# A change to a kernel

A Trainium2 kernel in raw Bass. Each change is traced through the code before it is run; then its result is given, and at the end why.

## The inputs

From the reference program:

~~~python
D_MODEL = 1024
BATCH = 1
SEQ = 256
DEPTH = 1
CHUNK = 64
ATT_HEADS = 8
HEAD_DIM = 64
ATT_WIDTH = ATT_HEADS * HEAD_DIM
LRU_WIDTH = D_MODEL - ATT_WIDTH
LRU_BLOCKS = 8
LRU_BLOCK_DIM = LRU_WIDTH // LRU_BLOCKS
CONV_WIDTH = 4
LRU_C = 8.0
Q_BLOCK = 128
N_GROUPS = 4
EXPERTS_PER_GROUP = 8
TOP_K_INNER = 2
D_EXPERT = 256
RMS_EPS = 1e-6
IN_SIZES = (ATT_WIDTH, ATT_WIDTH, ATT_WIDTH, ATT_HEADS, LRU_WIDTH, LRU_WIDTH)
IN_COLS = sum(IN_SIZES)
DEPTH_2 = 4
N_MIXERS = 3
D_FF = 2816
NORM_EPS = 1e-6
HALF_STEP = 0.5
ML_HEADS = 4
ML_DQK = D_MODEL // 8
ML_DV = D_MODEL // 4
ML_CHUNK = 64
ML_CONV = 4
ML_GATE_CAP = 15.0
ML_IN = 2 * ML_HEADS * ML_DQK + 2 * ML_HEADS * ML_DV + 2 * ML_HEADS
RW_HEAD = 64
RW_HEADS = D_MODEL // RW_HEAD
RW_LORA_W = 64
RW_LORA_A = 64
RW_LORA_G = 128
RW_LN_EPS = 64e-5
RT_HEADS = 4
RT_DK = D_MODEL // RT_HEADS
RT_DV = 2 * RT_DK
RT_CHUNK = 128
RT_ROPE_BASE = 10000.0
RT_IN = 2 * RT_HEADS * RT_DK + 2 * RT_HEADS * RT_DV
F32 = jnp.float32
def setup_inputs(seed=0):
    out = dict(first_inputs(seed))
    for name, value in second_inputs(seed + 1).items():
        if name != "x":
            out[name + "_2"] = value
    return out
def setup_inputs(seed=0):
    import zlib
    import numpy as np
    out = dict(_drawn_inputs(seed))
    spreads = {}
    factors = {'b_a': 8.0, 'b_x': 4.278, 'b_group': 2.821}
    for name, (base, spread) in spreads.items():
        noise = np.random.default_rng([zlib.crc32(name.encode()), seed]).standard_normal(out[name].shape)
        drawn = base * np.exp(spread * noise) if base else spread * noise
        out[name] = jnp.asarray(drawn.astype(out[name].dtype))
    for name, factor in factors.items():
        out[name] = (out[name] * factor).astype(out[name].dtype)
    return out
~~~

## The kernel

This version passes the check below. Parts that the changes do not touch are left out, as marked.

~~~python
from contextlib import ExitStack
import concourse.bass as bass
import numpy as np
from concourse import mybir
F32, F32R, I32 = mybir.dt.float32, mybir.dt.float32r, mybir.dt.int32
ACT, ALU = mybir.ActivationFunctionType, mybir.AluOpType
AX = mybir.AxisListType.X
P, T, D = 128, 256, 1024
KT, TT = D // P, T // P
RING, BANKS = 3, 4
PW = 256
EPS = 1e-6
# ... lines 13 to 16 left out
GROUPS, PER_GROUP = 4, 8
EXPERTS = GROUPS * PER_GROUP
D_FF, DEPTH_2 = 2816, 4
FF_UNITS = D_FF // PW
ML_HEADS, ML_DK, ML_DV = 4, 128, 256
RT_HEADS, RT_DK, RT_DV = 4, 256, 512
RW_HEADS, RW_N, RW_CHUNK = 16, 64, 64
# ... lines 24 to 31 left out
VEC_TILES = -(-VEC_ROWS // P)
# ... lines 33 to 74 left out
class Counts:
# ... lines 76 to 80 left out
        self.norms = 0
        self.lows = 0
        self.x_stats = 0
        self.sums = 0
        self.adds = 0
        self.gain = 0
        self.hi = 0
        self.hidden = 0
        self.end = "load"
        self.times = 1.0
        self.late = []
    @property
    def quarter(self):
        return 4 * self.x if self.end in ("plain", "norm") else 4 * (self.x - 1)
    def crossed(self):
        if self.end in ("plain", "norm"):
            self.x += 1
            self.sums += 1
        if self.end == "norm":
            self.adds += 1
            self.gain += 1
# ... lines 102 to 108 stand in the diff
        self.end, self.times, self.late = kind, times, [self.p - 2, self.p - 1]
    def units(self, n):
        self.p += 3 * n
        self.n += 2 * n
# ... lines 113 to 115 left out
def block_kernel(nc, d, out, consts, decays):
    ctx = ExitStack()
    with ctx:
        def sem(name):
            return ctx.enter_context(nc.semaphore(name))
# ... lines 121 to 127 left out
        X = sb("X", [P, TT, D])
        act_at = top[0]
        act_hi = sb("act_hi", [P, KT, T], F32R)
        act_lo = sb("act_lo", [P, KT, T], F32R)
# ... lines 132 to 137 left out
        gain = sb("gain", [P, D])
        vecs = sb("vecs", [P, VEC_TILES * P])
# ... lines 140 to 146 left out
        rstd = sb("rstd", [P, 4])
# ... lines 148 to 150 left out
        scratch = sb("scratch", [P, TT, D])
        silu_out = sb("silu_out", [P, 2, 2 * T])
        gated = sb("gated", [P, 2, 2 * T])
        diag = gated[:, 0, 0:TT * P].rearrange("p (t c) -> p t c", t=TT)
# ... lines 155 to 164 left out
        bank = [ctx.enter_context(nc.psum_tensor(f"bank{i}", [P, 512], F32)) for i in range(BANKS)]
        acc = [ctx.enter_context(nc.psum_tensor(f"acc{i}", [P, 512], F32)) for i in range(BANKS)]
# ... lines 167 to 170 left out
        evacuated = [sem(f"evacuated{i}") for i in range(BANKS)]
        acc_done = sem("acc_done")
        acc_scaled = sem("acc_scaled")
        acc_summed = sem("acc_summed")
        acc_rstd = sem("acc_rstd")
        x_loaded = sem("x_loaded")
        x_quarter = sem("x_quarter")
        x_summed_act, x_summed_dve = sem("x_summed_act"), sem("x_summed_dve")
        x_rstd = sem("x_rstd")
# ... lines 180 to 186 stand in the diff
        weighted = sem("weighted")
        small_loaded = sem("small_loaded")
        consts_loaded = sem("consts_loaded")
        setup_pe, setup_dve, setup_act = sem("setup_pe"), sem("setup_dve"), sem("setup_act")
        own_act = own_dve = own_pool = None
# ... lines 192 to 214 left out
        def col_view(slot, cols=PW, rows=P):
# ... lines 216 to 218 left out
        def act_split(act, slot, loads, used, size=KT * PW, rows=P):
            act.wait_ge(raw_loaded[slot], 16 * loads)
            if used is not None:
                act.wait_ge(tensor_done, used)
            act.activation(w_hi[0:rows, slot, 0:size], raw[0:rows, slot, 0:size], ACT.Copy).then_inc(hi_made, 1)
        def dve_split(dve, p, slot, size=KT * PW, rows=P):
            dve.wait_ge(hi_made, p + 1)
            dve.tensor_tensor(w_lo[0:rows, slot, 0:size], raw[0:rows, slot, 0:size],
                              w_hi[0:rows, slot, 0:size].bitcast(F32), ALU.subtract).then_inc(lo_made, 1)
        ODD = {}
        def loads(q):
            return q // RING + 1 - (EXPERTS if q >= MOE_PANEL + 3 * EXPERTS else 0)
# ... lines 231 to 234 left out
        def dve_ahead(dve, p):
            q = p + RING
            if q < TOTAL_PANELS:
                dve_split(dve, q, q % RING, *ODD.get(q, ()))
        def pe_result_free(pe, n):
            if n >= BANKS:
                pe.wait_ge(evacuated[n % BANKS], n // BANKS)
        def wait_evacuated(eng, n):
            eng.wait_ge(evacuated[n % BANKS], n // BANKS + 1)
# ... lines 244 to 247 left out
        def pe_columns_T(pe, b, slot, hi=act_hi, lo=act_lo, wait=None):
# ... lines 249 to 256 left out
        def pe_columns_tok(pe, b, slot, hi=act_hi, lo=act_lo):
            for t in range(TT):
                for k in range(KT):
                    w, tok = slice(k * PW, k * PW + PW), slice(t * P, t * P + P)
# ... lines 261 to 263 left out
        def pe_narrow(pe, n, a, cols):
            pe_result_free(pe, n)
            for t in range(TT):
                for k in range(KT):
                    tok = slice(t * P, t * P + P)
# ... lines 269 to 272 left out
        def pe_rows(pe, slot, k0, start, hi=mix_hi, lo=mix_lo):
            for k in range(2):
                for t in range(TT):
                    for half in range(2):
                        w, tok = slice(k * D + half * 512, k * D + half * 512 + 512), slice(t * P, t * P + P)
# ... lines 278 to 280 left out
        def pe_last_rows(pe, panels, ready):
            for t in range(TT):
                tok = slice(t * P, t * P + P)
# ... lines 284 to 286 left out
                for k in range(2):
                    for half in range(2):
                        w = slice(k * D + half * 512, k * D + half * 512 + 512)
                        last = split_product(pe, acc[2 * t + half][:, :], hi[:, k0 + k, tok], lo[:, k0 + k, tok],
# ... lines 291 to 293 left out
                slot, hi, lo, k0 = panels[1]
                if t == 0:
                    ready(1)
                for half in range(2):
                    for k in range(2):
                        w = slice(k * D + half * 512, k * D + half * 512 + 512)
# ... lines 300 to 307 stand in the diff
                columns(pe, n % BANKS, p % RING, **(more if j == 0 else {})).then_inc(tensor_done, 1)
        def wait_x(eng, c, t, half):
            if c.end == "load":
                eng.wait_ge(x_loaded, 16)
# ... lines 312 to 367 stand in the diff
                        dve.wait_ge(tensor_done, c.e)
# ... lines 369 to 408 stand in the diff
                own_pool(pool.tensor_scalar(msq[:, out:out + 1], ssq[:, a:a + 1], ssq[:, a + 1:a + 2], eps, ALU.add, ALU.add))
                pool.tensor_tensor(rstd[:, out:out + 1], msq[:, out:out + 1], exponent[:, 0:1], ALU.pow).then_inc(ready, 1)
            for t in range(TT):
                if c.end == "norm":
                    pool.wait_ge(acc_summed, 4 * c.adds + 2 * t + 2)
                    rstd_of(2 * t, t, EPS / c.times ** 2, acc_rstd)
                    if not norm:
                        continue
                pool.wait_ge(x_summed_act, 2 * c.x_stats + t + 1)
                pool.wait_ge(x_summed_dve, 2 * c.x_stats + t + 1)
                rstd_of(4 + 2 * t, 2 + t, EPS, x_rstd)
# ... lines 420 to 444 stand in the diff
                pool.wait_ge(x_quarter, 4 * c.x)
            pool.dma_start(gain[:, :], src.partition_broadcast(P)).then_inc(gain_loaded, 16)
        def loops(c, units):
            return (units - 1) // 2 - units % 2
        def sp_units(sp, c, units, gate, up, down):
            p0 = c.p
            for j, src in enumerate((gate(0), up(0))):
                sp_panel(sp, p0 + j, (p0 + j) % RING, [(col_view((p0 + j) % RING), src)])
            with sp.Fori(0, loops(c, units)) as i:
                for h in range(2):
                    for j, (src, view) in enumerate(((gate, col_view), (up, col_view), (down, row_view))):
                        off = 2 + 3 * h + j
                        u = 2 * i + h + (1 if j < 2 else 0)
                        sp_panel(sp, 6 * i + (p0 + off), (p0 + off) % RING, [(view((p0 + off) % RING), src(u))])
            tail = p0 + 2 + 6 * loops(c, units)
            for un in range(1 + 2 * loops(c, units), units):
                for j, (src, view, u) in enumerate(((gate, col_view, un), (up, col_view, un),
                                                    (down, row_view, un - 1))):
# ... lines 463 to 476 stand in the diff
            def down(p, off, i2, u_mod, start):
                pe.wait_ge(lo_made, p + 1)
                pe.wait_ge(hidden_ready, i2)
                pe_rows(pe, (p0 + off) % RING, 2 * u_mod, start).then_inc(tensor_done, 1)
            def step(i, h, start):
                off = 2 + 3 * h
                pair(6 * i + (p0 + off), off, i)
                down(6 * i + (p0 + off + 2), off + 2, 2 * i + (c.hidden + h + 1), h, start)
            pair(p0, 0, 0, first=True)
            step(0, 0, True)
            step(0, 1, False)
            with pe.Fori(1, loops(c, units)) as i:
                for h in range(2):
                    step(i, h, False)
            tail = 2 + 6 * loops(c, units)
            for un in range(1 + 2 * loops(c, units), units):
                pair(p0 + tail, tail, 0)
                if un < units - 1:
                    down(p0 + tail + 2, tail + 2, c.hidden + un, (un - 1) % 2, False)
                tail += 3
            def ready(i):
                pe.wait_ge(lo_made, p0 + tail + i)
                pe.wait_ge(hidden_ready, c.hidden + units - 1 + i)
            pe_last_rows(pe, [((p0 + tail - 1 + i) % RING, mix_hi, mix_lo, 2 * ((units + i) % 2)) for i in range(2)], ready)
        def act_units(act, c, units):
            p0, r0, e0 = c.p, c.n, c.e
            def silu(u, h, off, i):
                r = r0 + 2 * u
                act.wait_ge(tensor_done, 6 * i + (e0 + off + 1))
                act.activation(silu_out[:, h, :], bank[r % BANKS][:, :], ACT.Silu).then_inc(evacuated[r % BANKS], 1)
            def cast(u, h, i):
                r = r0 + 2 * u + 1
                act.wait_ge(evacuated[r % BANKS], i + (r // BANKS + 1))
                act.activation(mix_hi[:, 2 * h:2 * h + 2, :].rearrange("p a b -> p (a b)"), gated[:, h, :],
                               ACT.Copy).then_inc(hi_done, 1)
# ... lines 512 to 535 left out
        def dve_units(dve, c, units):
            p0, r0, hi0, e0 = c.p, c.n, c.hi, c.e
            def gate(un, h, i, off):
                r = r0 + 2 * un
                b, b2 = r % BANKS, (r + 1) % BANKS
                dve.wait_ge(evacuated[b], i + (r // BANKS + 1))
                dve.wait_ge(tensor_done, 6 * i + (e0 + off + 2))
                dve.tensor_tensor(gated[:, h, :], silu_out[:, h, :], bank[b2][:, :],
                                  ALU.mult).then_inc(evacuated[b2], 1)
            def low(h, u):
                dve.wait_ge(hi_done, u + (hi0 + 1))
                dve.tensor_tensor(mix_lo[:, 2 * h:2 * h + 2, :].rearrange("p a b -> p (a b)"), gated[:, h, :],
                                  mix_hi[:, 2 * h:2 * h + 2, :].rearrange("p a b -> p (a b)").bitcast(F32),
                                  ALU.subtract).then_inc(hidden_ready, 1)
# ... lines 550 to 583 left out
        for name, (first, rows) in VEC.items():
# ... lines 585 to 606 left out
        def act_setup(act):
            act.dma_start(X[:, :, :], d["x"][0].rearrange("(t p) c -> p t c", p=P)).then_inc(x_loaded, 16)
            act.dma_start(con[:, :], consts).then_inc(consts_loaded, 16)
            act.wait_ge(setup_dve, 2)
            for dst, src in small_loads:
                act.dma_start(dst, src).then_inc(small_loaded, 16)
            act.wait_ge(small_loaded, 16 * len(small_loads))
            act.activation(narrow_hi[:, :, :], narrow[:, :, :], ACT.Copy).then_inc(setup_act, 1)
            for p in range(RING):
                act_split(act, p, 1, None)
        def dve_setup(dve):
# ... lines 618 to 621 left out
            dve.tensor_tensor(narrow_lo[:, :, :], narrow[:, :, :], narrow_hi[:, :, :].bitcast(F32),
                              ALU.subtract).then_inc(setup_dve, 1)
            dve.wait_ge(setup_pe, 1)
            dve.tensor_copy(vecs[:, :], acc[0][:, 0:VEC_TILES * P]).then_inc(setup_dve, 1)
# ... lines 626 to 660 left out
        def pool_att(pool, c):
# ... lines 662 to 671 left out
            c.ends("plain")
        A_ORDER = [("f", 0), ("c", 0)] + [("lru", j) for j in range(4)]
        for h in range(ATT_HEADS + 2):
            if h < ATT_HEADS:
                A_ORDER.append(("scores", h))
            if 1 <= h <= ATT_HEADS:
                A_ORDER.append(("turn", h - 1))
            if h >= 2 and h % 2 == 1:
# ... lines 680 to 688 stand in the diff
            pe_project(pe, c, 4, pe_columns_T)
            c.p += 4; c.n += 4; c.e += 4
            for key, j in A_RES.items():
                kind, h = key
                n = c.n + j
                b = bank[n % BANKS]
                if kind == "f":
                    pe_narrow(pe, n, 0, 8)
                    continue
# ... lines 698 to 708 left out
                elif kind == "scores":
# ... lines 710 to 714 left out
                    for t, cols, at in ((1, T, 0), (0, P, T)):
                        dst, q = b[:, at:at + cols], qz[:, h, t * P:t * P + P]
# ... lines 717 to 723 left out
                else:
                    for h2 in range(2):
                        head = 2 * h + h2
                        wait_evacuated(pe, c.n + A_RES[("turn", head)])
                        dst = b[64 * h2:64 * h2 + 64, :]
# ... lines 729 to 746 left out
        def act_att(act, c):
# ... lines 748 to 750 left out
            for j, (part, half) in enumerate(A_PANELS):
# ... lines 752 to 768 left out
                last.then_inc(evacuated[(c.n + j) % BANKS], 1)
# ... lines 770 to 775 left out
            act.activation(lf_b[:, :, :], lf_b[:, :, :], ACT.Exp, scale=-1.0).then_inc(forget, 1)
# ... lines 777 to 781 left out
            act.activation(sp_[:, 1, :], sp_[:, 0, :], ACT.Exp, scale=-1.0).then_inc(lru_exp, 1)
# ... lines 783 to 803 left out
                    act.wait_ge(tensor_done, c.e + A_RES[("turn", h - 2)] + 1)
# ... lines 805 to 813 left out
                act.wait_ge(tensor_done, c.e + A_RES[("turn", h)] + 1)
# ... lines 815 to 828 left out
        def dve_att(dve, c):
# ... lines 830 to 890 left out
            def dve_values(pair):
                n = c.n + A_RES[("values", pair)]
                dve.wait_ge(mixed_hi, pair + 1)
                dve.tensor_tensor(mix_lo[:, pair, :], bank[n % BANKS][:, 0:T], mix_hi[:, pair, :].bitcast(F32),
                                  ALU.subtract).then_inc(evacuated[n % BANKS], 1)
            for h in range(ATT_HEADS):
# ... lines 897 to 906 left out
                for t, cols, at in ((1, T, 0), (0, P, T)):
                    p = probs[:, h % 2, at:at + cols]
                    dve.tensor_scalar(p, p, sums[:, h, t:t + 1], None, ALU.mult).then_inc(probs_scaled, 1)
# ... lines 910 to 980 left out
        def sp_moe(sp, c):
# ... lines 982 to 986 left out
            first = [sp.value_load(g_id[0:1, r:r + 1], min_val=0, max_val=GROUPS - 1) * PER_GROUP for r in range(GROUPS)]
            for (kind, u), p in MOE_PAN.items():
                at = (p - MOE_PANEL) % RAW_RING
                if p >= MOE_PANEL + RAW_RING:
                    sp.wait_ge(lo_made, p - (RAW_RING - 1))
                src = flat[kind][bass.ds(first[u // PER_GROUP] + u % PER_GROUP, 1)].rearrange("a p k c -> p (a k) c")
# ... lines 993 to 1005 stand in the diff
                return bank[N[key] % BANKS]
            def gather(r, half):
                b = result("gather", r, half)
                pe.wait_ge(take_made, r)
                for k in range(4):
                    for t in range(TT):
                        col = (4 * half + k) * P
                        last = pe.matmul(b[:, k * P:k * P + P], X[:, t, col:col + P], moe_take[:, r - 1, t, :],
# ... lines 1014 to 1046 left out
            def columns(kind, u):
# ... lines 1048 to 1050 left out
                if u < DENSE:
                    pe_columns_T(pe, N[kind, u] % BANKS, slot).then_inc(tensor_done, 1)
                    return
                r, dst = u // PER_GROUP - 1, part[u % 2][:, PW * (kind == "U"):PW * (kind == "U") + PW]
# ... lines 1055 to 1059 left out
            def turn(u):
                pe.wait_ge(product_ready, u - DENSE + 1)
                for m in range(2):
                    last = pe.transpose(part[u % 2][:, m * P:m * P + P], gated[:, u % 2, m * P:m * P + P], ident)
                last.then_inc(tensor_done, 1)
# ... lines 1065 to 1082 left out
            def scatter(r):
                for t in range(TT):
                    for half in range(2):
                        if t == 0:
                            pe.wait_ge(out_lo, 2 * (r - 1) + half + 1)
                        to, cols = moe_back[:, r - 1, t * P:t * P + P], slice(half * 512, half * 512 + 512)
                        pe.matmul(acc[2 * t + half][:, :], to, moe_xhi[:, r - 1, cols], start=False, stop=False)
                        last = pe.matmul(acc[2 * t + half][:, :], to, moe_xlo[:, r - 1, cols], start=False, stop=r == 3)
                        if r == 3:
                            last.then_inc(tensor_done if t == half == 1 else acc_done, 1)
# ... lines 1093 to 1123 left out
        def act_moe(act, c):
# ... lines 1125 to 1141 left out
            def gather(r, half):
                b = got("gather", r, half)
                for j in range(4):
                    k = 4 * half + j
                    last = act.activation(moe_xhi[:, r - 1, k * P:k * P + P], b[:, j * P:j * P + P], ACT.Copy,
                                          scale=vecs[:, g + k:g + k + 1])
# ... lines 1148 to 1206 left out
        def dve_moe(dve, c):
# ... lines 1208 to 1337 left out
            def hidden_lo(u):
                h = u % 2
                dve.wait_ge(hi_done, hi0 + u + 1)
                if u < DENSE:
                    dve.tensor_tensor(mix_lo[:, 2 * h:2 * h + 2, :].rearrange("p a b -> p (a b)"), gated[:, h, :],
                                      mix_hi[:, 2 * h:2 * h + 2, :].rearrange("p a b -> p (a b)").bitcast(F32),
                                      ALU.subtract).then_inc(hidden_ready, 1)
                else:
                    dve.tensor_tensor(mix_lo[:, 2 * h:2 * h + 2, 0:P], part[h][:, 0:2 * P].rearrange("p (a b) -> p a b", a=2),
                                      mix_hi[:, 2 * h:2 * h + 2, 0:P].bitcast(F32), ALU.subtract).then_inc(hidden_ready, 1)
            def outputs(u):
                r = u // PER_GROUP - 1
                for half in range(2):
                    cols = slice(half * 512, half * 512 + 512)
                    dve.wait_ge(out_hi, 2 * r + half + 1)
                    dve.tensor_tensor(moe_xlo[:, r, cols], outs[half][:, :], moe_xhi[:, r, cols].bitcast(F32),
                                      ALU.subtract).then_inc(out_lo, 1)
# ... lines 1355 to 1395 left out
        def dve_final(dve, c):
            dve_cross(dve, c)
            dve.wait_ge(gain_loaded, 16 * (c.gain + 1))
            for t in range(TT):
                dve.wait_ge(x_rstd, 2 * (c.x_stats - 1) + t + 1)
                for half in range(2):
                    cols = slice(half * 512, half * 512 + 512)
                    dve.scalar_tensor_tensor(X[:, t, cols], X[:, t, cols], rstd[:, 2 + t:3 + t], gain[:, cols],
                                             ALU.mult, ALU.mult).then_inc(x_quarter, 1)
            c.x += 1; c.gain += 1
        def norm_col(l, j):
            return VEC["norm_g"][0] + (l * 6 + j) * 8
        def sp_ffn(sp, c, l, half):
            gu = d["ffn_w_gu_2"][l, half].rearrange("(k p) c -> p k c", p=P)
            down = d["ffn_w_down_2"][l, half].rearrange("(u k p) c -> u p k c", p=P, k=2)
            at = lambda u, first: gu[:, :, bass.ds(u * PW + first, PW)] if not isinstance(u, int) else \
                gu[:, :, u * PW + first:u * PW + first + PW]
# ... lines 1413 to 1421 stand in the diff
            act_cross(act, c, norm_col(l, 4 * half))
            act_units(act, c, FF_UNITS)
            c.units(FF_UNITS)
            c.ends("norm", 0.5)
        def dve_ffn(dve, c, l, half):
            dve_cross(dve, c, norm_col(l, 4 * half))
            dve_units(dve, c, FF_UNITS)
            c.units(FF_UNITS)
# ... lines 1430 to 1444 left out
        def pe_out_panels(pe, c, panels, ready, src):
# ... lines 1446 to 1450 left out
            def last_ready(i):
                pe.wait_ge(lo_made, c.p + panels - 1 + i)
# ... lines 1453 to 1475 left out
            for j in range(4):
                p = c.p + 12 + j
                sp_panel(sp, p, p % RING, [(row_view(p % RING), w[j])])
# ... lines 1479 to 1487 stand in the diff
            pe_project(pe, c, 4, pe_columns_T)
            c.p += 4; c.n += 4; c.e += 4
            for key, j in ML_RES.items():
                n = c.n + j
                b = bank[n % BANKS]
                if key == "if":
                    pe_narrow(pe, n, 44 + 8 * r, 8)
                    continue
                pe_result_free(pe, n)
# ... lines 1497 to 1546 left out
            pe_out_panels(pe, c, 4, lambda j: ml_dve.wait(pe, f"low{j}", r), lambda j: (mix_hi, mix_lo, 2 * j))
            c.hi += 4
            c.ends("norm")
        def act_ml(act, c, r):
            act_cross(act, c, norm_col(3 * r, 2))
            for j in range(12):
# ... lines 1553 to 1563 left out
                last.then_inc(evacuated[n % BANKS], 1)
# ... lines 1565 to 1730 left out
            for j in range(8):
                p = c.p + 24 + j
                sp_panel(sp, p, p % RING, [(row_view(p % RING), w[j])])
# ... lines 1734 to 1742 stand in the diff
            pe_project(pe, c, 8, pe_columns_T)
            c.p += 8; c.n += 8; c.e += 8
            for key, j in RT_RES.items():
                n = c.n + j
                b = bank[n % BANKS]
                pe_result_free(pe, n)
# ... lines 1749 to 1778 left out
            pe_out_panels(pe, c, 8, lambda j: rt_dve.wait(pe, f"low{j}"), lambda j: rt_out(2 * j))
            c.hi += 8
            c.ends("norm")
        def act_rt(act, c):
# ... lines 1783 to 1785 left out
            for j in range(24):
# ... lines 1787 to 1790 left out
                if 8 <= j < 16:
                    act.activation(rt_v[:, :, (j - 8) * PW:(j - 7) * PW], pair,
                                   ACT.Copy).then_inc(evacuated[n % BANKS], 1)
                elif j >= 16:
                    act.activation(rt_g[:, 2 * j - 32:2 * j - 30, :], pair, ACT.Silu).then_inc(evacuated[n % BANKS], 1)
                act_ahead(act, c.p + j, c.e + j)
            c.p += 24; c.n += 24; c.e += 24
            def outputs(h):
                for i in range(2):
                    wait_evacuated(act, c.n + RT_RES[f"turn{h}{i}"])
                    hi, lo, k = rt_out(4 * h + 2 * i)
                    act.activation(hi[:, k:k + 2, :], rt_g[:, 4 * h + 2 * i:4 * h + 2 * i + 2, :],
                                   ACT.Copy).then_inc(hi_done, 1)
# ... lines 1804 to 1821 left out
        def dve_rt(dve, c):
# ... lines 1823 to 1844 left out
            for j in range(24):
                if j < 8:
# ... lines 1847 to 1854 left out
                    dst = (rt_q, rt_k)[j // 4]
# ... lines 1856 to 1910 left out
        L, CHUNKS = RW_CHUNK, T // RW_CHUNK
# ... lines 1912 to 2000 left out
        def pe_rw(pe, c):
# ... lines 2002 to 2076 left out
            for ch in range(CHUNKS):
                tok = slice(ch * L, ch * L + L)
# ... lines 2079 to 2120 left out
            def turn(*part):
                b = B("turn", *part)
                rw_dve.wait(pe, ("scale", *part))
                k0, k1 = rw_cols(part)
                for k, rows in each(k0, k1):
                    last = pe.matmul(b[rows, k * L:k * L + L], rw_Y[rows, part[0], k * L:k * L + L], ident[rows, rows],
                                     start=True, stop=True)
                done(last)
# ... lines 2129 to 2170 left out
        def act_rw(act, c):
            late, p0 = c.late, c.p
# ... lines 2173 to 2180 left out
            def high(x, quarters=range(4)):
                i = RW_MIXES.index(x)
                if i >= 2 and 0 in quarters:
                    act.wait_ge(tensor_done, E[{"a": ("k", 3), "g": ("l1", "w"), "r": ("l1", "a"), "v": ("l1", "g")}[x]])
                for q in quarters:
                    act.wait_ge(rw_mixed, 4 * i + q + 1)
                    act.activation(rw_set(x)[0][:, 2 * q:2 * q + 2, :], rw_s0[:, 2 * q:2 * q + 2, :],
                                   ACT.Copy).then_inc(rw_mhi, 1)
# ... lines 2189 to 2247 left out
            for j in range(4):
# ... lines 2249 to 2256 left out
                elif j == 1:
                    rw_act.done(act.activation(rw_end[:, :, :], rw_w[:, :, L - 1::L], ACT.Exp, scale=-KAPPA), "end")
                    rw_act.wait(act, "end")
# ... lines 2260 to 2276 left out
            def square(*part):
                k0, k1 = rw_cols(part)
                cols = slice(k0 * L, k1 * L)
# ... lines 2280 to 2287 left out
            for ch in range(CHUNKS):
                for half in range(2):
                    act.wait_ge(tensor_done, E["rhs", ch, half])
                    cols = slice(256 * half, 256 * half + 256)
                    rw_act.done(act.activation(rw_rhs[:, cols], acc[half][:, 0:256], ACT.Copy), ("rhs", ch, half))
                for half in range(2):
                    b = got("u", ch, half)
                    cols = slice(256 * half, 256 * half + 256)
# ... lines 2296 to 2300 left out
                for half in range(2):
                    b = got("y", ch, half)
                    cols = slice(256 * half, 256 * half + 256)
                    read(act.activation(rw_Y[:, ch, cols], b[:, 0:256], ACT.Copy), "y", ch, half)
# ... lines 2305 to 2309 left out
            rw_moved(c)
            act_ahead(act, c.p, c.e)
            act_ahead(act, c.p + 1, c.e + 1)
# ... lines 2313 to 2319 stand in the diff
                dve.wait_ge(tensor_done, E[key])
                return bank[N[key] % BANKS]
            def read(last, *key):
                last.then_inc(evacuated[N[key] % BANKS], 1)
# ... lines 2324 to 2332 left out
            def low(x):
                hi, lo = rw_set(x)
                for q in range(4):
                    two = slice(2 * q, 2 * q + 2)
                    dve.wait_ge(rw_mhi, 4 * RW_MIXES.index(x) + q + 1)
                    dve.tensor_tensor(lo[:, two, :], rw_s0[:, two, :], hi[:, two, :].bitcast(F32),
                                      ALU.subtract).then_inc(rw_mlow, 1)
            def ahead(p):
                dve_split(dve, p0 + p, (p0 + p) % RING)
            def lora(i):
                dve.wait_ge(rw_lora_high, i + 1)
                dve.tensor_tensor(rw_lora_lo[:, i, :], rw_lora[:, i, :], rw_lora_hi[:, i, :].bitcast(F32),
# ... lines 2345 to 2351 stand in the diff
            low("k")
            ahead(1)
            ahead(2)
            mix("w")
            ahead(3)
            low("w")
# ... lines 2358 to 2433 left out
            for ch in range(CHUNKS):
                inv, yt, z = eight(rw_inv[:, ch, :]), eight(rw_Y[:, ch, :]), eight(rw_Z[:, ch, :])
                dve.wait_ge(tensor_done, E["T", ch])
# ... lines 2437 to 2443 left out
                tok = slice(ch * L, ch * L + L)
# ... lines 2445 to 2461 left out
                    read(dve.tensor_tensor(yt, yt, x[:, :], ALU.add), "X", ch, l)
                    rw_dve.done(dve.tensor_tensor(eight(z), eight(acc[ch][:, :]), mask(f"level{l + 1}"), ALU.mult),
                                ("link", ch, l + 1))
            def spread(a, n):
                return a.unsqueeze(2).to_broadcast([P, n, RW_N])
# ... lines 2467 to 2482 left out
            def scale(*part):
# ... lines 2484 to 2486 left out
                rw_dve.done(dve.tensor_tensor(y, y, spread(rw_var[:, part[0], k0:k1], k1 - k0), ALU.mult), ("scale", *part))
            def out(*part):
                k0, k1 = rw_cols(part)
                ch = part[0]
                tok = slice(ch * L, ch * L + L)
# ... lines 2492 to 2494 left out
                read(dve.tensor_tensor(y, eight(b[:, k0 * L:k1 * L]), rw_g[:, k0:k1, tok], ALU.mult), "turn", *part)
# ... lines 2496 to 2502 left out
            def state(ch, half):
                cols = slice(256 * half, 256 * half + 256)
                new, old = rw_S[:, (ch + 1) % 2, cols], rw_S[:, ch % 2, cols]
                end = rw_end[:, 4 * half:4 * half + 4, ch:ch + 1].to_broadcast([P, 4, RW_N])
                dve.wait_ge(tensor_done, E["S", ch, half])
# ... lines 2508 to 2552 left out
            rw_pool.done(pool.tensor_tensor(norm, norm, exponent[:, 0:32], ALU.pow), "norm")
# ... lines 2554 to 2570 left out
                    rw_pool.done(pool.tensor_tensor(v, v, exponent[:, 0:k1 - k0], ALU.pow), ("rstd", *part))
# ... lines 2572 to 2576 left out
        SEQ = [("att",), ("moe",), ("final",)]
        for l in range(DEPTH_2):
            SEQ += [("ffn", l, 0), (("ml", l // 3), ("rw",), ("rt",))[l % 3], ("ffn", l, 1)]
        PANELS = {"att": 14, "moe": 3 * EXPERTS, "final": 0, "ffn": 3 * FF_UNITS, "ml": ML_PANELS, "rw": RW_PANELS,
                  "rt": RT_PANELS}
        TOTAL_PANELS, LAST_X = sum(PANELS[k[0]] for k in SEQ), len(SEQ)
# ... lines 2583 to 2624 left out
        def _(dve):
            nonlocal own_dve
            own_dve = Order(dve, "dve")
# ... lines 2628 to 2664 left out
~~~

## The check

Each version is built for the chip and then run in the instruction-level simulator with its race detector on. The run must end, and the outputs must be finite and agree with the reference within bounds. A version can fail by a data race, a semaphore race, a deadlock, NaN or inf, wrong values, a read of memory that it has not written, or a refusal by the build. The simulator fills memory that was never written with NaN and refuses most reads of bytes that still belong to an earlier tile.

## Change 1, to the kernel above

~~~diff
--- before.py
+++ after.py
@@ -102,7 +102,6 @@
         self.x_stats += 1
         self.end = "ready"
     def norm(self, low=True):
-        self.n += KT // 2
         self.norms += 1
         self.lows += low
     def ends(self, kind, times=1.0):
@@ -180,7 +179,7 @@
         diag_ready = sem("diag_ready")
         turned = sem("turned")
         norm_hi = sem("norm_hi")
-        first_low = sem("first_low")
+        normed = sem("normed")
         gain_loaded = sem("gain_loaded")
         hi_done = sem("hi_done")
         hidden_ready = sem("hidden_ready")
@@ -300,8 +299,8 @@
                         last = split_product(pe, acc[2 * t + half][:, :], hi[:, k0 + k, tok], lo[:, k0 + k, tok],
                                              w_hi[:, slot, w], w_lo[:, slot, w], False, k == 1)
                     last.then_inc(tensor_done if t == half == 1 else acc_done, 1)
-        def pe_project(pe, c, panels, columns, **more):
-            for j in range(panels):
+        def pe_project(pe, c, panels, columns, first=0, **more):
+            for j in range(first, panels):
                 p, n = c.p + j, c.n + j
                 pe.wait_ge(lo_made, p + 1)
                 pe_result_free(pe, n)
@@ -312,56 +311,78 @@
             else:
                 eng.wait_ge(x_quarter, c.quarter + 2 * t + half + 1)
         def act_cross(act, c, g=None, dst=act_hi, low=True, late=True):
+            norm = c.end == "norm"
+            last = norm and g is None
             def acc_sum(q):
                 if q < 3:
                     act.wait_ge(acc_done, 3 * c.sums + q + 1)
                 else:
                     act.wait_ge(tensor_done, c.e)
-                act.activation(scratch[:, q // 2, q % 2 * 512:q % 2 * 512 + 512], acc[q][:, :], ACT.Square,
+                if q >= 2:
+                    act.wait_ge(acc_summed, 4 * c.adds + q - 1)
+                act.activation(silu_out[:, q % 2, :], acc[q][:, :], ACT.Square,
                                scale=1.0 / (32.0 * c.times), accum_out=ssq[:, q:q + 1]).then_inc(acc_summed, 1)
             def x_sum(t):
                 wait_x(act, c, t, 0)
                 act.activation(scratch[:, t, 0:512], X[:, t, 0:512], ACT.Square, scale=1.0 / 32.0,
                                accum_out=ssq[:, 4 + 2 * t:5 + 2 * t]).then_inc(x_summed_act, 1)
-            def turn(t):
+            def spread(t):
                 act.wait_ge(x_rstd, 2 * c.x_stats + t + 1)
                 act.activation(diag[:, t, :], ident, ACT.Copy, scale=rstd[:, 2 + t:3 + t]).then_inc(diag_ready, 1)
+            def high(t):
                 for j in range(KT // 2):
                     act.wait_ge(turned, 8 * c.norms + 4 * t + j + 1)
                     for m in range(2):
                         k = 2 * j + m
-                        last = act.activation(dst[:, k, t * P:t * P + P],
-                                              bank[(c.n + j) % BANKS][:, m * T + t * P:m * T + t * P + P],
-                                              ACT.Copy, scale=vecs[:, g + k:g + k + 1])
-                    if low:
-                        last.then_inc(norm_hi, 1)
-                    elif t == 1:
-                        last.then_inc(evacuated[(c.n + j) % BANKS], 1)
-            last = c.end == "norm" and g is None
-            if c.end == "norm":
+                        last = act.activation(dst[:, k, t * P:t * P + P], turn_place(c, t, k), ACT.Copy,
+                                              scale=vecs[:, g + k:g + k + 1])
+                    last.then_inc(norm_hi, 1)
+            def next_panel(i):
+                for p in c.late[i:i + 1] if late else []:
+                    if p + RING < TOTAL_PANELS:
+                        act_split(act, (p + RING) % RING, loads(p + RING), c.e, *ODD.get(p + RING, ()))
+            if norm:
                 acc_sum(0)
                 acc_sum(1)
             if not last:
                 x_sum(0)
-            if c.end == "norm":
+            if norm:
                 acc_sum(2)
+            if g is not None:
+                spread(0)
+            if norm:
                 acc_sum(3)
             if g is not None:
-                turn(0)
+                high(0)
             if not last:
                 x_sum(1)
             if g is not None:
-                turn(1)
+                next_panel(0)
+                spread(1)
+                high(1)
+                next_panel(1)
+                c.late = []
             c.crossed()
             if g is not None:
-                for p in c.late if late else []:
-                    if p + RING < TOTAL_PANELS:
-                        act_split(act, (p + RING) % RING, loads(p + RING), c.e, *ODD.get(p + RING, ()))
-                c.late = []
                 c.norm(low)
         def dve_cross(dve, c, g=None, low=True, late=True):
-            for t in range(TT):
-                if c.end == "plain":
+            def gained(t):
+                for half in range(2):
+                    q, cols = 2 * t + half, slice(half * 512, half * 512 + 512)
+                    if q < 3:
+                        dve.wait_ge(acc_done, 3 * c.sums + q + 1)
+                    else:
+                        dve.wait_ge(tensor_done, c.e)
+                    dve.tensor_tensor(scratch[:, t, cols], acc[q][:, :], gain[:, cols], ALU.mult).then_inc(acc_scaled, 1)
+            def add(t):
+                if c.end == "norm":
+                    dve.wait_ge(acc_rstd, 2 * c.adds + t + 1)
+                    for half in range(2):
+                        x, cols = X[:, t, half * 512:half * 512 + 512], slice(half * 512, half * 512 + 512)
+                        dve.wait_ge(acc_scaled, 4 * c.adds + 2 * t + half + 1)
+                        dve.scalar_tensor_tensor(x, scratch[:, t, cols], rstd[:, t:t + 1], x, ALU.mult,
+                                                 ALU.add).then_inc(x_quarter, 1)
+                elif c.end == "plain":
                     if t == 0:
                         dve.wait_ge(acc_done, 3 * c.sums + 2)
                     else:
@@ -369,40 +390,48 @@
                     for half in range(2):
                         x = X[:, t, half * 512:half * 512 + 512]
                         dve.tensor_tensor(x, x, acc[2 * t + half][:, :], ALU.add).then_inc(x_quarter, 1)
-                elif c.end == "norm":
-                    if t == 0:
-                        dve.wait_ge(gain_loaded, 16 * (c.gain + 1))
-                    dve.wait_ge(acc_rstd, 2 * c.adds + t + 1)
-                    for half in range(2):
-                        cols = slice(half * 512, half * 512 + 512)
-                        dve.scalar_tensor_tensor(scratch[:, t, cols], acc[2 * t + half][:, :], rstd[:, t:t + 1],
-                                                 gain[:, cols], ALU.mult, ALU.mult).then_inc(acc_scaled, 1)
-                    for half in range(2):
-                        cols = slice(half * 512, half * 512 + 512)
-                        dve.wait_ge(acc_scaled, 4 * c.adds + 2 * t + half + 1)
-                        dve.tensor_tensor(X[:, t, cols], X[:, t, cols], scratch[:, t, cols],
-                                          ALU.add).then_inc(x_quarter, 1)
-                if c.end == "norm" and g is None:
-                    continue
+            def x_sum(t):
                 wait_x(dve, c, t, 1)
                 dve.scalar_tensor_tensor(scratch[:, t, 512:D], X[:, t, 512:D], 1.0 / D, X[:, t, 512:D], ALU.mult, ALU.mult,
                                          accum_out=ssq[:, 5 + 2 * t:6 + 2 * t]).then_inc(x_summed_dve, 1)
-            if g is not None and low:
-                for t in range(TT):
-                    for j in range(KT // 2):
-                        dve.wait_ge(norm_hi, 8 * c.lows + 4 * t + j + 1)
-                        for m in range(2):
-                            k, tok = 2 * j + m, slice(t * P, t * P + P)
-                            last = dve.scalar_tensor_tensor(act_lo[:, k, tok],
-                                                            bank[(c.n + j) % BANKS][:, m * T + t * P:m * T + t * P + P],
-                                                            vecs[:, g + k:g + k + 1], act_hi[:, k, tok].bitcast(F32),
-                                                            ALU.mult, ALU.subtract)
-                        last.then_inc(evacuated[(c.n + j) % BANKS] if t else first_low, 1)
+            def lower(t):
+                for j in range(KT // 2):
+                    dve.wait_ge(norm_hi, 8 * c.norms + 4 * t + j + 1)
+                    for m in range(2):
+                        k, tok = 2 * j + m, slice(t * P, t * P + P)
+                        last = dve.scalar_tensor_tensor(act_lo[:, k, tok], turn_place(c, t, k), vecs[:, g + k:g + k + 1],
+                                                        act_hi[:, k, tok].bitcast(F32), ALU.mult, ALU.subtract)
+                    last.then_inc(normed, 1)
+            def next_panel(i):
+                for p in c.late[i:i + 1] if late else []:
+                    dve_ahead(dve, p)
+            norm = c.end == "norm"
+            if norm:
+                dve.wait_ge(gain_loaded, 16 * (c.gain + 1))
+                gained(0)
+            add(0)
+            if norm and g is None:
+                gained(1)
+                add(1)
+                c.crossed()
+                return
+            x_sum(0)
+            if norm:
+                gained(1)
+                if g is not None and low:
+                    lower(0)
+            add(1)
+            x_sum(1)
+            if g is not None:
+                if low and not norm:
+                    lower(0)
+                next_panel(0)
+                if low:
+                    lower(1)
+                next_panel(1)
+                c.late = []
             c.crossed()
             if g is not None:
-                for p in c.late if late else []:
-                    dve_ahead(dve, p)
-                c.late = []
                 c.norm(low)
         def pool_cross(pool, c, norm=True, low=True):
             def rstd_of(a, out, eps, ready):
@@ -420,25 +449,31 @@
             c.crossed()
             if norm:
                 c.norm(low)
+        def turn_place(c, t, k):
+            b = acc[2 * t + k // 2] if k < 4 else bank[(c.n + k // 2) % BANKS]
+            return b[:, k % 2 * P:k % 2 * P + P]
+        def pe_turn(pe, c, t, low=True):
+            pe.wait_ge(diag_ready, 2 * c.norms + t + 1)
+            for k in range(KT):
+                if k in (4, 6):
+                    if t == 0:
+                        pe_result_free(pe, c.n + k // 2)
+                    elif low:
+                        pe.wait_ge(normed, 8 * c.lows + k // 2 + 1)
+                    else:
+                        pe.wait_ge(norm_hi, 8 * c.norms + k // 2 + 1)
+                last = pe.matmul(turn_place(c, t, k), X[:, t, k * P:k * P + P], diag[:, t, :], start=True, stop=True)
+                if k % 2:
+                    last.then_inc(turned, 1)
         def pe_cross(pe, c, low=True):
             for t in range(TT):
-                pe.wait_ge(diag_ready, 2 * c.norms + t + 1)
-                for j in range(KT // 2):
-                    if t == 0:
-                        pe_result_free(pe, c.n + j)
-                    elif low:
-                        pe.wait_ge(first_low, 4 * c.lows + j + 1)
-                    for m in range(2):
-                        k = 2 * j + m
-                        last = pe.matmul(bank[(c.n + j) % BANKS][:, m * T + t * P:m * T + t * P + P],
-                                         X[:, t, k * P:k * P + P], diag[:, t, :], start=True, stop=True)
-                    last.then_inc(turned, 1)
+                pe_turn(pe, c, t, low)
             c.crossed()
             c.norm(low)
-        def after_norm(pe, n0):
+        def after_norm(pe, c, t):
             def wait(k):
                 if k % 2 == 0:
-                    wait_evacuated(pe, n0 + k // 2)
+                    pe.wait_ge(normed, 8 * (c.lows - 1) + 4 * t + k // 2 + 1)
             return wait
         def pool_load_gain(pool, c, src):
             if c.gain:
@@ -463,14 +498,14 @@
                     sp_panel(sp, tail + j, (tail + j) % RING, [(view((tail + j) % RING), src(u))])
                 tail += 3
             sp_panel(sp, tail, tail % RING, [(row_view(tail % RING), down(units - 1))])
-        def pe_units(pe, c, units, n0):
+        def pe_units(pe, c, units):
             p0, r0 = c.p, c.n
             def pair(p, off, i, first=False):
                 for j in range(2):
                     slot, r = (p0 + off + j) % RING, r0 + res_of(off) + j
                     pe.wait_ge(lo_made, p + (j + 1))
                     pe.wait_ge(evacuated[r % BANKS], i + r // BANKS)
-                    wait = after_norm(pe, n0) if first and j == 0 else None
+                    wait = after_norm(pe, c, 1) if first and j == 0 else None
                     pe_columns_T(pe, r % BANKS, slot, wait=wait).then_inc(tensor_done, 1)
             def res_of(off):
                 return 0 if off == 0 else 2 * ((off - 2) // 3 + 1)
@@ -680,9 +715,8 @@
                 A_ORDER.append(("values", (h - 3) // 2))
         A_RES = {key: j for j, key in enumerate(A_ORDER)}
         def pe_att(pe, c):
-            n0 = c.n
             pe_cross(pe, c)
-            pe_project(pe, c, 4, pe_columns_T, wait=after_norm(pe, n0))
+            pe_project(pe, c, 4, pe_columns_T, wait=after_norm(pe, c, 1))
             c.p += 4; c.n += 4; c.e += 4
             pe_project(pe, c, 2, pe_columns_tok)
             c.p += 2; c.n += 2; c.e += 2
@@ -993,13 +1027,11 @@
                 dst = moe_slab(p).rearrange("p (k c) -> p k c", c=D if kind == "D" else PW)
                 sp.dma_start(dst, src).then_inc(moe_loaded[at], 16)
         def pe_moe(pe, c):
-            n0 = c.n
             pe_cross(pe, c)
             N, E = moe_places(c)
             part, outs = moe_out_banks(N)
             hidden0 = c.hidden
-            for j in range(4):
-                wait_evacuated(pe, n0 + j)
+            pe.wait_ge(normed, 8 * c.lows)
             pe_narrow(pe, N["logits",], 8, 36)
             def result(*key):
                 pe_result_free(pe, N[key])
@@ -1413,9 +1445,8 @@
             sp_units(sp, c, FF_UNITS, lambda u: at(u, 0), lambda u: at(u, D_FF),
                      lambda u: down[u] if isinstance(u, int) else down[bass.ds(u, 1)].rearrange("a p k c -> p (a k) c"))
         def pe_ffn(pe, c, l, half):
-            n0 = c.n
             pe_cross(pe, c)
-            pe_units(pe, c, FF_UNITS, n0)
+            pe_units(pe, c, FF_UNITS)
             c.units(FF_UNITS)
             c.ends("norm", 0.5)
         def act_ffn(act, c, l, half):
@@ -1479,9 +1510,8 @@
         def ml_moved(c):
             c.p += 4; c.e += 4 + len(ML_ORDER); c.n += len(ML_ORDER)
         def pe_ml(pe, c, r):
-            n0 = c.n
             pe_cross(pe, c)
-            pe_project(pe, c, 4, pe_columns_T, wait=after_norm(pe, n0))
+            pe_project(pe, c, 4, pe_columns_T, wait=after_norm(pe, c, 1))
             c.p += 4; c.n += 4; c.e += 4
             pe_project(pe, c, 4, pe_columns_tok)
             c.p += 4; c.n += 4; c.e += 4
@@ -1734,9 +1764,8 @@
         def rt_out(tile):
             return (mix_hi, mix_lo, tile) if tile < 8 else (act_hi, act_lo, tile - 8)
         def pe_rt(pe, c):
-            n0 = c.n
             pe_cross(pe, c)
-            pe_project(pe, c, 8, pe_columns_T, wait=after_norm(pe, n0))
+            pe_project(pe, c, 8, pe_columns_T, wait=after_norm(pe, c, 1))
             c.p += 8; c.n += 8; c.e += 8
             pe_project(pe, c, 8, pe_columns_tok)
             c.p += 8; c.n += 8; c.e += 8
@@ -2313,7 +2342,7 @@
             c.p += 4; c.e += 4
             c.ends("norm")
         def dve_rw(dve, c):
-            own, n0, p0 = own_dve, c.n, c.p
+            own, p0 = own_dve, c.p
             dve_cross(dve, c, norm_col(1, 2), low=False, late=False)
             N, E = rw_places(c)
             def got(*key):
@@ -2345,7 +2374,7 @@
                                   ALU.subtract).then_inc(rw_lora_low, 1)
             for q in range(4):
                 two = slice(2 * q, 2 * q + 2)
-                wait_evacuated(dve, n0 + q)
+                dve.wait_ge(norm_hi, 8 * (c.norms - 1) + 4 + q + 1)
                 dve.tensor_scalar(rw_xx[:, two, 0:1], rw_h[:, two, 0:1], -1.0, None, ALU.mult)
                 own(dve.tensor_tensor(rw_xx[:, two, 1:T], rw_h[:, two, 0:T - 1], rw_h[:, two, 1:T], ALU.subtract))
                 mix("k", [q])
~~~

### Trace

1. Hunks in order.
- `Counts.norm`: drops `self.n += KT // 2`; the crossing takes no bank numbers.
- `first_low` becomes `normed`.
- `pe_project`: a `first=0` argument.
- `act_cross`: `acc_sum` dumps into `silu_out[:, q % 2, :]` and waits `acc_summed` for q >= 2; `turn` splits into `spread` and `high`; `norm_hi` always counts; late splits interleave.
- `dve_cross`: new `gained` (acc × gain into `scratch`, `acc_scaled`), `add`, `x_sum`, `lower` (`normed`), `next_panel`.
- `turn_place`, `pe_turn`: k < 4 in `acc[2t + k//2]`, k >= 4 in `bank[(c.n + 2 or 3) % 4]`.
- `after_norm`, `pe_units`, `pe_att`, `pe_moe`, `pe_ffn`, `pe_ml`, `pe_rt`: wait on `normed`.
- `dve_rw`: waits `norm_hi` instead of `evacuated`.

2. Which crossing meets what. `SEQ` starts att, moe, final, ffn(0,0), ml. The att crossing has `end == "load"`, the moe crossing `"plain"` (`c.ends("plain")`). In both, `acc_sum` and `gained` are skipped. `pe_ffn` ends with `c.ends("norm", 0.5)`, so a `"norm"` crossing occurs at the latest at ml after ffn(0,0). How moe ends is left out; it may bring one earlier.

3. Who reads `acc[q]` in a `"norm"` crossing? Take sums = s, adds = a.
- ScalarE `acc_sum(0)`: `act.wait_ge(acc_done, 3 * c.sums + q + 1)` = 3s+1, then `act.activation(silu_out[:, 0, :], acc[0][:, :], ACT.Square, ...)`.
- VectorE: `dve.wait_ge(gain_loaded, ...)`, then `gained(0)`, q = 0: `dve.wait_ge(acc_done, 3 * c.sums + q + 1)` = 3s+1, then `dve.tensor_tensor(scratch[:, 0, 0:512], acc[0][:, :], gain[:, cols], ALU.mult)`.
- q = 1: both wait 3s+2. q = 2: both wait 3s+3. q = 3: both wait `tensor_done >= c.e`.
Each `acc[q]` is `[P, 512]` fp32, 2 KiB per partition, one whole bank over all four quadrants.

4. Does any line order the two readers? The old VectorE read sat behind `dve.wait_ge(acc_rstd, 2 * c.adds + t + 1)`. Pool raises `acc_rstd` only after `pool.wait_ge(acc_summed, 4 * c.adds + 2 * t + 2)`, so ScalarE had finished both banks of tile t. In the new code that wait moved into `add`, which runs after `gained`. `gained(0)` has only `gain_loaded` and `acc_done` in front of it. `gain_loaded` comes from Pool's DMA behind `x_quarter >= 4 * c.x` of an earlier crossing, which carries nothing about this `acc_sum`. ScalarE waits on `acc_done`, `tensor_done` and its own `acc_summed`, never on `acc_scaled`. So one increment of `acc_done` releases both engines onto `acc[0]`, and the next onto `acc[1]`.

5. Is read against read harmless? The Trainium skill, "PSUM — Partial Sum Buffer", states that two different engines on one bank and quadrant at once raise the collision error, a ScalarE read with a VectorE read included, and that colliding readers mostly get wrong data. Both reads here cover the same bank on 128 partitions with no edge either way. This is a PSUM bank conflict.
Tile 1: `gained(1)` follows `add(0)`, whose `acc_rstd >= 2a+1` implies only `acc_summed >= 4a+2`. `acc_sum(2)` and `acc_sum(3)` are not covered, so `acc[2]` and `acc[3]` carry the same conflict.

6. `silu_out` as dump. `acc_sum(2)` rewrites half 0 after `acc_summed >= 4a+1`, `acc_sum(3)` half 1 after 4a+2; these are the increments of q = 0 and 1. Earlier VectorE `gate` reads of `silu_out` precede `hi_done`, `hidden_ready` and the last down rows, hence `acc_done`. Ordered for an ffn ending; mixer use of that space is left out.

7. `scratch` reuse. `gained(t)` writes; `add` reads after `acc_scaled >= 4a+2t+half+1`. ScalarE `x_sum(t)` overwrites columns 0:512 after `wait_x(act, c, t, 0)`, the increment of that very `add`; VectorE `x_sum` overwrites 512:D after `wait_x(dve, c, t, 1)`. Each half has its edge.

8. TensorE writes into `acc[2t]`, `acc[2t+1]`. `pe_turn` waits `diag_ready >= 2·norms+t+1`, behind `x_rstd`, behind both x sums, behind `x_quarter`, behind `add(t)`. For `"norm"`, `add(t)` follows `acc_scaled` and `acc_rstd`, so both readers are done. For `"plain"`, the adds themselves read `acc`. For `"load"`, `acc[0]` was read by `tensor_copy(vecs, acc[0]...)` with `setup_dve`, and VectorE's x sum comes later; part of the setup is left out.

9. TensorE pair j+1 against readers of pair j. k = 0,1 → acc[2t]; 2,3 → acc[2t+1]; 4,5 → bank n+2; 6,7 → bank n+3, columns 0:128 and 128:256. `turned` rises once per pair, and each pair has its own bank. `lower` waits `norm_hi >= 8·norms+4t+j+1`, after ScalarE's last read of that pair. For t = 1, k = 4: `normed >= 8·lows+3` is tile 0's j = 2; k = 6: +4 is j = 3. With `low=False` the same counts on `norm_hi`. Sound.

10. Counts. `norm_hi` now rises 8 on every norm, and its waits use `c.norms`. `normed` rises 8 only when `low`, and its waits use `c.lows`. After `c.norm`, `after_norm(pe, c, 1)` at k = 0 gives 8(lows−1)+5, at k = 6 gives 8·lows, which is also `pe_moe`'s value. `dve_rw` q = 3 waits 8·norms. All reachable.

11. Bank numbering. The old crossing took 4 numbers and gave each `evacuated` one increment; both are gone, so `n // BANKS` still counts and the residues are unchanged. `pe_result_free(pe, c.n + 2)` frees the bank for tile 0. The first projection panel writes `bank[c.n]`, untouched by the turn, and waits up to 8·lows inside; the third panel, on bank n+2, follows it. For rw, `pe_rw` is left out.

12. Deadlock in a `"norm"` crossing? ScalarE: sums 0, 1, x_sum(0) (needs `add(0)`, needs `acc_summed >= 4a+2`, already issued), sum 2, spread(0), sum 3, high(0), x_sum(1). VectorE: gained(0), add(0), x_sum(0), gained(1), lower(0), add(1). `lower(0)` needs `high(0)`, which needs `tensor_done >= c.e` and tile 0's turn; neither needs `add(1)`. `add(1)` needs `acc_summed >= 4a+4`, issued before `high(0)`. `next_panel(0)` on ScalarE precedes VectorE's `hi_made` wait without depending on `lower(1)`. No cycle.

13. Operands. `gained` has one PSUM and one SBUF tensor input; `add` is all SBUF from partition 0 with a `[P, 1]` scalar. Values: scratch × rstd + x equals the old acc × rstd × gain + x up to rounding.

14. Weighing. Counts, numbering and arithmetic hold through the load and plain crossings. The one fault the printed lines show is in steps 4 and 5: ScalarE `acc_sum(0)` and VectorE `gained(0)` read `acc[0]` on the same `acc_done` value, with no order on any schedule, at the first `"norm"` crossing. The remaining doubt is whether the detector reports two reads of one bank. The forecast is a PSUM bank conflict, reported as a data race.

Verdict before the run: it fails with a data race (chance of passing: 17 in 100).

### Result

The version failed with a data race.

~~~text
PsumBankConflict: PSUM bank conflict (core 0): Activation READ(acc0) and the earlier DVE READ(acc0) both use PSUM bank 4, partitions 0-31, and nothing orders them: the earlier instruction is DVE instruction #475 and engine Activation is only synchronized with DVE instructions through #473.
Prior Instruction I-5607 : DVE TensorTensor wait:S[acc_done]>=7 out=[dt.float32@scratch_67_set:[[2048, 128], [1, 512]]] in=[dt.float32@acc0_set:[[512, 128], [1, 512]], dt.float32@gain_57_set:[[1024, 128], [1, 512]]] op=AluOpType.mult  update:S[acc_scaled]++1
Current Instruction I-2755 : ACT Activation wait:S[acc_done]>=7 out=[dt.float32@silu_out_68_set:[[1024, 128], [1, 512]], dt.float32@ssq_63_set:[[8, 128], [1, 1]]] in=[dt.float32@acc0_set:[[512, 128], [1, 512]], 0, 0.0625, 0] func=ActivationFunctionType.Square  update:S[acc_summed]++1
~~~

## Trying a fix

Steps 4 and 5 found this. DVE I-5607 is `gained(0)` and Activation I-2755 is `acc_sum(0)`; both wait `acc_done>=7`, so `c.sums` is 2. Bank 4 is `acc0`. Step 5's tile 1 pair has the same gap and gets the same cure: VectorE waits on `acc_summed`.

~~~diff
--- before.py
+++ after.py
@@ -374,4 +374,5 @@
                     else:
                         dve.wait_ge(tensor_done, c.e)
+                    dve.wait_ge(acc_summed, 4 * c.adds + q + 1)
                     dve.tensor_tensor(scratch[:, t, cols], acc[q][:, :], gain[:, cols], ALU.mult).then_inc(acc_scaled, 1)
             def add(t):
~~~

Each `gained` read now follows the ScalarE sum of its own bank, for all four q. The new risk is a cycle: `acc_sum(3)` stands behind `spread(0)`, which needs `x_rstd` and so both tile 0 sums, but VectorE issues `x_sum(0)` before `gained(1)`. No count changes. What remains is a hidden fault in left-out mixer code, such as another use of `silu_out` or `scratch`; a pass is likelier than not. Chance of passing: 77 in 100.

The patched version passed the check.

The run confirms that the wait closes the race on `acc[0]` in the simulator; the patched version was not run on a chip. It cures the fault. The cover for `acc[1]` to `acc[3]` follows from the same line with the other q, but no run tested those banks alone. Given up is the overlap of `gained` with ScalarE's sum of the same bank; the moved multiply of each tile stays ahead of VectorE's wait on `acc_rstd` for that tile. No printed line shows another place to mend.

## Why change 1 failed

The deciding rule is in the Trainium skill, "PSUM — Partial Sum Buffer": two engines may not be on one bank and quadrant at once, even if both only read. Before the change, Pool's `acc_rstd`, raised only after ScalarE's sums of a tile, stood ahead of VectorE's reads of that tile.

A chip would be harmed when the reads overlap: the skill reports error 1004 and mostly wrong data for colliding readers (not run here).

The trace in hindsight. Steps 3 to 5 decided it, and they hold. The doubt in step 14 is settled: the detector reports two reads of one bank. The conflict on `acc[1]` to `acc[3]` (steps 4, 5) was not reported: the one message printed names `acc0` only; the patched version puts the same wait before those reads. Step 2 left moe's ending open; the scale 0.0625 together with `c.sums` = 2 places the conflict likely after ffn(0,0). Steps 6 and 11 rested partly on left-out mixer lines and step 8 on left-out setup lines; the patched version keeps that code and passes, which clears it in the simulator only. Step 12's order of work still holds with the added wait.

To carry over. When a PSUM read is moved ahead of the wait that used to guard it, check whether that wait also ordered it against another engine's access to the same bank and quadrant. Waiting on the same producer count does not by itself order two engines with each other, and two engines' reads of one bank and quadrant collide when they overlap.
